# A change to a kernel

A Trainium2 kernel in raw Bass. Each change is traced through the code before it is run; then its result is given, and at the end why.

## The inputs

From the reference program:

~~~python
D_MODEL = 2048
BATCH = 1
SEQ = 128
DEPTH = 1
DEC_BATCH = 1
DEC_SEQ = 256
PAST_LEN = 128
GRID_W = 64
D_MIX = D_MODEL
GLA_WIDTH = D_MIX // 2
GLA_HEADS = 4
GLA_DV = GLA_WIDTH // GLA_HEADS
GLA_DK = GLA_DV // 2
GLA_KDIM = GLA_HEADS * GLA_DK
GLA_RANK = 16
GLA_TAU = 16.0
GLA_CHUNK = 64
HY_WIDTH = D_MIX - GLA_WIDTH
HY_ORDER = 2
HY_SHORT = 3
HY_BANDS = 16
HY_PE_DIM = 1 + 2 * HY_BANDS
HY_FILTER_HIDDEN = 64
HY_TARGET = 1e-2
HY_FAST_PCT = 0.3
HY_SLOW_PCT = 1.5
N_GROUPS = 4
EXP_PER_GROUP = 4
N_EXPERTS = N_GROUPS * EXP_PER_GROUP
TOP_K_IN_GROUP = 2
D_EXPERT = D_MODEL // 4
N_IN_COLS = 2 * GLA_KDIM + 2 * GLA_WIDTH + 2 * GLA_RANK + (HY_ORDER + 1) * HY_WIDTH
EPS = 1e-6
kernel_name = 'hybrid_gla_hyena_hmoe_diffusion_step'
~~~

The reference program's inputs, by name, type and shape:

~~~text
x_prompt: float32 [1, 128, 2048]
x_sample: float32 [1, 256, 2048]
c: float32 [1, 2048]
state_gla_fwd: float32 [1, 1, 4, 128, 256]
state_gla_bwd: float32 [1, 1, 4, 128, 256]
c_ctx: float32 [2048]
w_ada: float32 [1, 2048, 12288]
b_ada: float32 [1, 12288]
g_pre_mix: float32 [1, 2048]
g_post_mix: float32 [1, 2048]
g_pre_ffn: float32 [1, 2048]
g_post_ffn: float32 [1, 2048]
w_in: float32 [1, 2048, 6176]
w_dec_f: float32 [1, 16, 512]
b_dec_f: float32 [1, 512]
w_dec_b: float32 [1, 16, 512]
b_dec_b: float32 [1, 512]
g_gla: float32 [1, 256]
hy_conv_w: float32 [1, 3, 3072]
hy_conv_b: float32 [1, 3072]
hy_w1: float32 [1, 33, 64]
hy_b1: float32 [1, 64]
hy_w2: float32 [1, 64, 64]
hy_b2: float32 [1, 64]
hy_w3: float32 [1, 64, 4096]
hy_freq: float32 [1, 64]
hy_bias: float32 [1, 2, 1024]
g_hy: float32 [1, 1024]
w_out: float32 [1, 2048, 2048]
w_router_grp: float32 [1, 2048, 4]
b_router_grp: float32 [1, 4]
w_router_exp: float32 [1, 2048, 16]
b_router_exp: float32 [1, 16]
w_exp_gate: float32 [1, 16, 2048, 512]
w_exp_up: float32 [1, 16, 2048, 512]
w_exp_down: float32 [1, 16, 512, 2048]
~~~

## The kernel

This version passes the check below. Parts that the changes do not touch are left out, as marked.

~~~python
import math
from contextlib import ExitStack
import numpy as np
import concourse.bass as bass
from concourse import mybir
F32 = mybir.dt.float32
I32 = mybir.dt.int32
ALU = mybir.AluOpType
ACT = mybir.ActivationFunctionType
AX = mybir.AxisListType
P = 128
D = 2048
KT = D // P
SEQ, DEC = 128, 256
NT = (SEQ + DEC) // P
TOK = NT * P
# ... lines 17 to 25 left out
NG, EPG = 4, 4
NE = NG * EPG
DE = 512
EPS = 1e-6
NCOL = 512
# ... lines 31 to 34 left out
BLK = 64
MAXB = NE + (2 * TOK - 2) // BLK
Y_ROWS = (NE - 1) * BLK + 3 * DEC
# ... lines 38 to 46 left out
def shape_constants():
# ... lines 48 to 54 left out
    for j in range(4):
        total[32 * j + np.arange(NG + NE), np.arange(NG + NE)] = 1
    rows = np.concatenate([np.arange(BLK) - BLK, BLK * np.arange(MAXB + 2), BLK * np.arange(TOK // BLK) + 0.5,
                           np.full(MAXB + 1, TOK / P)])
    rows[BLK + MAXB + 2] = -0.5
    tokens = np.arange(P)[:, None] + P * np.arange(NT)[None, :] - TOK
    lower = (np.arange(P) >= BLK)[:, None]
# ... lines 62 to 69 left out
    base = np.concatenate([ident, tri, sel.reshape(P, 2 * P), total, np.tile(rows, (P, 1)), tokens, lower, shifts, conds.reshape(P, 64)], 1).astype(np.float32)
    masks = np.zeros((P, 2, P), np.int32)
    i = np.arange(P)
    same = (i[:, None] // CHUNK) == (i[None, :] // CHUNK)
    masks[:, 0] = same & (i[:, None] <= i[None, :])
    masks[:, 1] = same & (i[:, None] >= i[None, :])
# ... lines 76 to 78 left out
    back = [m.T / n for m, n in zip(ahead[:2] + ahead, (P, P, 2 * P, 2 * P, 2 * P, 2 * P))]
# ... lines 80 to 83 left out
    for tiles in TILES:
        n = P * len(tiles)
        for a, t in enumerate(tiles):
# ... lines 87 to 89 left out
            pe[:, t * P:(t + 1) * P] = np.concatenate([t01[:, None], np.cos(ang), -np.sin(ang)], 1).T
            decay[:, t] = np.exp(-t01[:, None] * rate.astype(np.float64))
    return dict(k_base=base, k_masks=masks, k_dft=dft.astype(np.float32).reshape(P, -1), k_pe=pe, k_decay=decay)
N_ROWS = BLK + MAXB + 2 + TOK // BLK + MAXB + 1
class Engine:
    def __init__(self, eng, step_sem):
        self.e, self.step, self.n, self.last = eng, step_sem, {}, None
    def op(self, ins, sem=None):
        sem = self.step if sem is None else sem
        ins.then_inc(sem, 1)
        self.n[sem.name] = self.n.get(sem.name, 0) + 1
        self.last = (sem, self.n[sem.name])
# ... lines 102 to 108 left out
AT_GAIN = AT_MOD + 6 * NCOL
# ... lines 110 to 112 left out
def build(nc, T):
    ctx = ExitStack()
    with ctx:
# ... lines 116 to 118 left out
        def S(name):
            if name not in sems:
                sems[name] = ctx.enter_context(nc.semaphore(name))
            return sems[name]
# ... lines 123 to 130 left out
        masks = sb("masks", [P, 2, P], I32)
# ... lines 132 to 141 left out
        tab_i = sb("tab_i", [P, NE + 1], I32)
        idx_i = sb("idx_i", [P, MAXB + 1], I32)
# ... lines 144 to 149 left out
        pos_row = base[:, at_row:at_row + BLK]
        blk_row = base[:, at_row + BLK:at_row + BLK + MAXB + 2]
        over_row = base[:, at_row + BLK + MAXB + 2:at_row + BLK + MAXB + 2 + TOK // BLK]
        none_row = base[:, at_row + N_ROWS - MAXB - 1:at_row + N_ROWS]
        tok_less = base[:, at_row + N_ROWS:at_row + N_ROWS + NT]
        second_half = base[:, at_row + N_ROWS + NT:at_row + N_ROWS + NT + 1]
        shift_rows = base[:, at_row + N_ROWS + NT + 1:at_row + N_ROWS + NT + 33]
        conds = base[:, at_row + N_ROWS + NT + 33:at_row + N_ROWS + NT + 97].rearrange("p (h n) -> p h n", h=2)
        ps = ctx.enter_context(nc.psum_tensor("ps", [P, 8, NCOL], F32))
        def region(start, *shape, rows=P):
            n = int(np.prod(shape))
            assert start + n <= ARENA, (start, n)
            v = arena[0:rows, start:start + n]
# ... lines 163 to 172 left out
        w1s = region(24576, HID, rows=PE_DIM)
        w2s = region(24640, 2 * HID, rows=HID)
        pe_sb = region(24768, TOK, rows=PE_DIM)
        ftmp = region(23552, 2, TOK)
        rowsA = region(25856, P, rows=82)
        rowsB = region(25984, P, rows=96)
# ... lines 179 to 197 left out
        Yb = region(MIX + 3072, NROW, HALF)
        fs = region(MIX + 6144, NT, HALF)
        temps = [fs[:, 0, :], fs[:, 1, :], fs[:, 2, :], region(15104, HALF), region(15616, HALF), region(17920, HALF)]
        odd_rows = [temps[3], ff[:, 1, 1, :]]
        dft = region(MIX + 7680, NTAB, P)
        decay = region(16384, NT, HALF)
        z2 = region(21504, NT, 2, HALF)
        w3 = region(24576, HALF)
        biasr = region(25600, HALF)
        def at(start, *shape, rows=P):
            v = mem[0:rows, start:start + int(np.prod(shape))]
            names = "abc"[:len(shape)]
            return v.rearrange(f"p ({' '.join(names)}) -> p {' '.join(names)}", **dict(zip(names, shape)))
        wq = [at(AT_ARENA + MIX, 8, NCOL), at(AT_ARENA + 2 * MIX + 1024, 8, NCOL)]
        q_shift = at(AT_ARENA + 1536, NCOL)
        scale_sums = at(AT_ARENA + 10240, NCOL)
        wr = at(AT_GAIN, KT, 32)
        br = mem[:, AT_GAIN + 512:AT_GAIN + 512 + NG + NE]
        rt_at = [AT_GAIN + 544]
        rT = hdn[:, :]
        def small(*shape):
            v = at(rt_at[0], *shape)
            rt_at[0] += int(np.prod(shape))
            assert rt_at[0] <= MEM
            return v
        r_log, r_ex, r_grp = small(NT, NG + NE), small(2, NT, 4), small(NT, 4)
        r_t4, r_pri, r_oh = small(NT, 4), small(NT, 4), small(2, NT, 4)
        r_top, r_t1, r_pg, r_m2 = small(NT), small(NT), small(NT), small(NT)
        r_one, r_pair, r_slot = small(2, NT, NE), small(NT, NE), small(NT, NE)
        r_nb, r_end, r_first, r_cmp = small(NE), small(NE), small(NE), small(NE, TOK // BLK)
        r_sl, r_n, r_pos = small(2 * NT), small(2 * NT), small(2 * NT)
        r_step, r_blk, r_tok = small(2 * NT, MAXB + 2), small(2 * NT, MAXB + 1), small(2 * NT, BLK)
# ... lines 230 to 237 stand in the diff
            i = (LOADS_A_EXPERT * e + j) % len(MOE_SLOTS)
            return mem[:, MOE_SLOTS[i]:MOE_SLOTS[i] + SLOT].rearrange("p (k n) -> p k n", k=8 if j < 4 else 2)
        hgT = at(43008, KT, BLK)
        heT = at(43008 + KT * BLK, 4, BLK)
        hg = at(AT_MOD, D // 2)
        he = at(AT_MOD + D, DE, rows=BLK)
        sg = at(AT_GAIN + 512, DE, rows=BLK)
        ysl = at(AT_GAIN + 1024, 2, NCOL)
        yga_at = [MOE_SLOTS[i] + o for i in (6, 7, 8) for o in (0, D)]
        yga = [[at(yga_at[2 * t + r], D) for r in range(2)] for t in range(NT)]
        gate_sb = at(MOE_SLOTS[0], 4, NCOL)
        prompt_gate_sb = at(MOE_SLOTS[0] + D, 4, NCOL)
        ysq = at(MOE_SLOTS[1], 4, NCOL)
# ... lines 251 to 256 stand in the diff
        out_rows = [T["y_prompt"][0], T["y_sample"][0, 0:P], T["y_sample"][0, P:2 * P]]
        uses, used = {}, {b: [] for b in range(8)}
        def nth_read(reader, key):
            names = used[uses[key][0]]
            return sum(reader in uses[k][1] for k in names[:uses[key][2]])
        def wait_read(eng, reader, key):
            eng.wait_ge(S(f"free_{reader}{uses[key][0]}"), nth_read(reader, key))
        def take(pe, bank, key, readers=("dve",)):
            assert key not in uses, key
            if used[bank]:
                for r in uses[used[bank][-1]][1]:
                    wait_read(pe, r, used[bank][-1])
            uses[key] = (bank, readers, len(used[bank]) + 1)
            used[bank].append(key)
        def filled(key):
            return S(f"full{uses[key][0]}")
        def read(eng, key):
            bank, _, nth = uses[key]
            eng.wait_ge(S(f"full{bank}"), nth)
            return bank
        def freed(reader, key):
            return S(f"free_{reader}{uses[key][0]}")
        loads, released = [], []
        def slot_view(slot):
            at_ = SLOT * slot if slot < RING else AT_ARENA + 3 * MIX
            return mem[:, at_:at_ + SLOT]
        def next_slot(pe, src):
            i = len(loads)
            slot = (0, 1, 2, 3, 0, 1, 2, 3, 0, 1, 2, 3, 0, 1, 3, 0)[i] if i < KT else (i - KT + 1) % 2
            nth = 1 + sum(n == slot for n, _ in loads)
            loads.append((slot, src))
            pe.wait_ge(S(f"ring{slot}"), 16 * nth)
# ... lines 289 to 299 left out
        w_ada, w_in, w_out = T["w_ada"][0], T["w_in"][0], T["w_out"][0]
# ... lines 301 to 305 left out
        CHUNKS, PIECES = 16, 8
# ... lines 307 to 314 left out
        def piece_src(n):
            q, a, b = chunk_place(n // PIECES)
            rows = n % PIECES * 2 * P
            cols = q * D + 2 * a * NCOL
            return w_ada[rows:rows + 2 * P, cols:cols + 2 * NCOL].rearrange("(k p) (j c) -> p k j c", p=P, c=NCOL)[
# ... lines 320 to 334 left out
        def _(pe):
# ... lines 336 to 743 left out
            for t in range(NT):
                for s in range(t + 1):
                    m = mm(ps[:, 3, t * NE:(t + 1) * NE], tri if s == t else ones[:, :], r_pair[:, s, :],
# ... lines 747 to 749 left out
            for s in range(NT):
                m = mm(ps[:, 6, 0:NE], ones[:, :], r_pair[:, s, :], start=(s == 0), stop=(s == NT - 1),
# ... lines 752 to 758 left out
            pe.sem_inc(S("x_turns"), 1)
            pe.wait_ge(S("first_rows"), 1)
            for part in range(2):
# ... lines 762 to 764 left out
                if part == 1:
                    pe.wait_ge(S("tables_ready"), 1)
                    end = pe.value_load(tab_i[0:1, 0:1], min_val=1, max_val=MAXB)
                for t in range(NT):
                    if part == 0:
                        wait_read(pe, "act", f"h2{t}3")
                    for a in range(2):
                        cols = h_tm[:, t, (2 * a + part) * NCOL:(2 * a + part + 1) * NCOL]
                        m = mm(ps[BLK * a:BLK * (a + 1), 2 + part, :], r_here[:, t, :], cols, start=(t == 0),
# ... lines 774 to 777 left out
            for a in range(2):
                mm(ps[BLK * a:BLK * (a + 1), 7, 0:MAXB + 1], ones[:, 0:BLK], none_row, start=True, stop=False,
                   skip_group_check=True)
            for i in range(2 * NT):
                for a in range(2):
                    m = mm(ps[BLK * a:BLK * (a + 1), 7, 0:MAXB + 1], r_tok[:, i, :], r_blk[:, i, :], start=False,
                           stop=(i == 2 * NT - 1), skip_group_check=True)
            m.then_inc(filled("index"), 1)
            for j in range(LOADS_A_EXPERT):
                pe.sem_inc(S(f"used{j}"), 1)
            pe.wait_ge(S("rows_kept"), 2)
            turn_rows()
            def scatter_rows():
                pe.wait_ge(S("last_rows"), 1)
                take(pe, 6, "scatter", ("act",))
                for t in range(NT):
                    for c in range(2):
                        m = mm(ps[BLK * c:BLK * (c + 1), 6, t * P:(t + 1) * P], r_last[:, t, :], ident[:, :],
# ... lines 796 to 800 left out
            def expert_block(e, b):
                pe.wait_ge(S("he_ready"), b + 1)
                pe.wait_ge(S("x_turned"), b * 2 + 2)
                for kh in range(2):
                    for which in range(2):
                        weights_in(e, 2 * kh + which)
                    for k in range(8):
                        for which in range(2):
                            half = slice(BLK * which, BLK * (which + 1))
# ... lines 810 to 814 left out
                pe.nop(nofuse=True)
                turn_rows()
                pe.wait_ge(S("he_ready"), b + 2)
                pe.nop(nofuse=True)
                for q in range(4):
                    m = tr(ps[:, 1, q * BLK:(q + 1) * BLK], he[:, q:DE:4], ident[0:BLK, 0:BLK])
                m.then_inc(S("he_turns"), 1)
                pe.wait_ge(S("he_turned"), b + 2)
                pe.wait_ge(S("y_read_act"), b + 1)
                pe.wait_ge(S("y_read_dve"), b + 1)
                for kh in range(2):
                    weights_in(e, 4 + kh)
                    for k in range(2):
                        for n in range(4):
                            half = slice(BLK * (n % 2), BLK * (n % 2 + 1))
# ... lines 830 to 834 left out
            for e in range(NE):
                if e > 0:
                    end = pe.value_load(tab_i[0:1, e:e + 1], min_val=1, max_val=MAXB)
                with pe.Fori(first, end) as b:
                    expert_block(e, b)
                first = end
                if e == 0:
                    nblk = pe.value_load(tab_i[0:1, NE - 1:NE], min_val=NE, max_val=MAXB)
# ... lines 843 to 851 left out
            def kept_rows(t, bank):
                for j in range(4):
                    half = slice(BLK * (j % 2), BLK * (j % 2 + 1))
                    m = mm(ps[:, bank + j, :], scat[half, t, :], ysl[half, j // 2, :], start=False, stop=True)
# ... lines 856 to 858 left out
            pe.wait_ge(S("x_turned"), nblk * 2 + 2)
            pe.nop(nofuse=True)
# ... lines 861 to 863 left out
            pe.wait_ge(S("y_read_act"), nblk + 1)
            pe.wait_ge(S("y_read_dve"), nblk + 1)
            pe.nop(nofuse=True)
# ... lines 867 to 878 left out
        def _(sp):
            def small_loads():
                sp.dma_start(base[:, :], T["k_base"]).then_inc(S("in_base"), 16)
                sp.dma_start(rowsA[0:16, :], T["c_ctx"].rearrange("(k p) -> k p", p=P)).then_inc(S("in_rowsA"), 16)
                sp.dma_start(rowsA[16:32, :], T["c"][0].rearrange("(k p) -> k p", p=P)).then_inc(S("in_rowsA"), 16)
                sp.dma_start(rowsA[32:40, :], T["g_hy"][0].rearrange("(k p) -> k p", p=P)).then_inc(S("in_rowsA"), 16)
                sp.dma_start(rowsA[40:42, :], T["g_gla"][0].rearrange("(k p) -> k p", p=P)).then_inc(S("in_rowsA"), 16)
                sp.dma_start(rowsA[42:46, :], T["b_dec_f"][0].rearrange("(k p) -> k p", p=P)).then_inc(S("in_rowsA"), 16)
                sp.dma_start(rowsA[46:50, :], T["b_dec_b"][0].rearrange("(k p) -> k p", p=P)).then_inc(S("in_rowsA"), 16)
                sp.dma_start(rowsA[50:66, :], T["b_ada"][0, SCALE * D:(SCALE + 1) * D].rearrange("(k p) -> k p", p=P)
                             ).then_inc(S("in_rowsA"), 16)
                sp.dma_start(rowsA[66:82, :], T["g_pre_mix"][0].rearrange("(k p) -> k p", p=P)).then_inc(S("in_rowsA"), 16)
# ... lines 891 to 918 left out
            wu, wg, wd = T["w_exp_up"][0], T["w_exp_gate"][0], T["w_exp_down"][0]
# ... lines 920 to 947 left out
            for e in range(NE):
                done = sp.value_load(tab_i[0:1, e:e + 1], min_val=1, max_val=MAXB)
                for j in range(LOADS_A_EXPERT):
                    later = LOADS_A_EXPERT * e + j + len(MOE_SLOTS)
                    if later < LOADS_A_EXPERT * NE:
                        sp.wait_ge(S(f"used{j}"), done + 1)
                        sp.nop(nofuse=True)
# ... lines 955 to 964 left out
        def _(pool):
# ... lines 966 to 979 left out
            bias = T["b_ada"][0].rearrange("(q j n) -> j q n", j=4, n=NCOL)
# ... lines 981 to 985 left out
            for i, name in enumerate(("g_post_mix", "g_pre_ffn", "g_post_ffn")):
                rows = T[name].rearrange("a (j n) -> (a j) n", j=4)
                pool.dma_start(gain[0:P:32, i + 1, :], rows).then_inc(S("in_rows"), 16)
                for g0 in (0, 2):
                    pool.dma_start(gain[32 * g0 + 1:32 * g0 + 64:32, i + 1, :], rows[2 - g0:4 - g0, :]
# ... lines 991 to 996 left out
            for j in range(4):
                r = 32 * j
                pool.dma_start(wdec[r:r + RANK, 0, :], T["w_dec_f"][0]).then_inc(S("in_dec"), 16)
                pool.dma_start(wdec[r + RANK:r + 2 * RANK, 1, :], T["w_dec_b"][0]).then_inc(S("in_dec"), 16)
            pool.dma_start(masks[:, :, :], T["k_masks"]).then_inc(S("in_masks"), 16)
            w3v = T["hy_w3"][0].rearrange("h (d o c) -> h d o c", d=2, o=2)
            def load_w3(hb, o):
                for d in range(2):
                    pool.dma_start(w3[HID * d:HID * (d + 1), :], w3v[:, d, o, hb * HALF:(hb + 1) * HALF]
                                   ).then_inc(S("in_w3"), 16)
            pool.wait_ge(S("hdn_ready"), 1)
            load_w3(0, 0)
            for h in range(HEADS):
                if h == 0:
                    pool.wait_ge(S("ks_ready"), 2)
                else:
                    wait_read(pool, "dve", f"o{h - 1}2")
                for d, name in enumerate(("state_gla_fwd", "state_gla_bwd")):
                    pool.dma_start(Sst[:, d, 2, :], T[name][0, 0, h]).then_inc(S("in_s0"), 16)
                wait_read(pool, "dve", f"upd{h}11")
                for d, name in enumerate(("new_fwd", "new_bwd")):
                    pool.dma_start(T[name][0, 0, h], Sst[:, d, 1, :]).then_inc(S("state_out"), 16)
            wait_read(pool, "dve", "o32")
            wait_read(pool, "act", "o32")
            pool.dma_start(decay, T["k_decay"][:, :, 0:HALF]).then_inc(S("in_decay"), 16)
            pool.dma_start(dft, T["k_dft"].rearrange("p (i m) -> p i m", m=P)).then_inc(S("in_dft"), 16)
            for hb in range(2):
                for o in range(2):
                    ho = 2 * hb + o
                    cols = slice(hb * HALF, (hb + 1) * HALF)
                    if ho > 0:
                        pool.wait_ge(S("taps_read"), ho)
                        load_w3(hb, o)
                        if ho == 2:
                            pool.dma_start(decay, T["k_decay"][:, :, cols]).then_inc(S("in_decay"), 16)
                        pool.wait_ge(S("G_done"), ho)
                    pool.dma_start(biasr, T["hy_bias"][0, o:o + 1, cols].broadcast_to([P, HALF])).then_inc(S("in_bias"), 16)
                    if ho > 0:
                        rows = slice((NE - 1) * BLK + (ho - 1) * DEC, (NE - 1) * BLK + ho * DEC)
                        pool.dma_start(y_dram[rows, :], T["x_sample"][0]).then_inc(S("y_filled"), 16)
            pool.wait_ge(S("in_base"), 16)
            pool.dma_start(y_dram[Y_ROWS:Y_ROWS + 1, :].rearrange("o (r n) -> (o r) n", r=8), base[2:10, 2 * P:4 * P]
                           ).then_inc(S("y_filled"), 16)
            pool.wait_ge(S("mod_ready"), 1)
            pool.dma_start(gate_dram[0].rearrange("(j n) -> j n", j=4), mod[0:P:32, 2, :]).then_inc(S("gate_rows"), 16)
            for g0 in (0, 2):
                pool.dma_start(gate_dram[1].rearrange("(j n) -> j n", j=4)[2 - g0:4 - g0, :],
                               mod[32 * g0 + 1:32 * g0 + 64:32, 2, :]).then_inc(S("gate_rows"), 16)
            wait_read(pool, "dve", "c32")
            for t in range(NT):
                pool.dma_start(x_sb[:, t, :], x_rows[t]).then_inc(S("in_x_again"), 16)
            pool.wait_ge(S("gate_rows"), 48)
            wait_read(pool, "act", "yT17")
            for t in range(NT):
                pool.dma_start(y_sb[:, t, :], gate_dram[COND[t]:COND[t] + 1, :].broadcast_to([P, D])
                               ).then_inc(S("in_gate"), 16)
            g.op(nc.gpsimd.memset(wr, 0.0))
            g.sync()
            wrg, wre = T["w_router_grp"][0], T["w_router_exp"][0]
            pool.dma_start(wr[:, :, 0:NG], wrg.rearrange("(k p) n -> p k n", p=P)).then_inc(S("in_router"), 16)
            pool.dma_start(wr[:, :, NG:NG + NE], wre.rearrange("(k p) n -> p k n", p=P)).then_inc(S("in_router"), 16)
            pool.dma_start(br[:, 0:NG], T["b_router_grp"].broadcast_to([P, NG])).then_inc(S("in_router"), 16)
            pool.dma_start(br[:, NG:NG + NE], T["b_router_exp"].broadcast_to([P, NE])).then_inc(S("in_router"), 16)
            pool.wait_ge(S("mod_ready"), 3)
            pool.dma_start(prompt_gate.rearrange("o (j n) -> (o j) n", j=4), mod[0:P:32, 5, :]
                           ).then_inc(S("prompt_gate_row"), 16)
            pool.wait_ge(S("h_stored"), 16 * NT)
            pool.wait_ge(S("tables_ready"), 1)
            wait_read(pool, "dve", "index")
            nblk = pool.value_load(tab_i[0:1, NE - 1:NE], min_val=NE, max_val=MAXB)
            def fetch(b):
                pool.wait_ge(S("x_turns"), b * 2 + 1)
                pool.nop(nofuse=True)
                nc.gpsimd.tensor_copy(idx_now[:, :], idx_i[:, bass.ds(b, 1)]).then_inc(S("idx_in"), 1)
                pool.wait_ge(S("idx_in"), b)
                pool.nop(nofuse=True)
                pool.indirect_dma_start(out=hg, out_offset=None, in_=half_rows,
                                        in_offset=bass.IndirectOffsetOnAxis(ap=idx_now[:, :], axis=0),
                                        bounds_check=2 * TOK - 1, oob_is_err=False).then_inc(S("x_gathered"), 16)
            def gather_y(index, tiles):
                for t in tiles:
                    for r in range(2):
                        i = r * NT + t
                        pool.indirect_dma_start(out=yga[t][r], out_offset=None, in_=y_dram,
# ... lines 1081 to 1090 stand in the diff
            pool.wait_ge(S("y_stored"), stored * 32 + 1)
            pool.nop(nofuse=True)
            pool.wait_ge(S("slots_split"), 1)
            i = LOADS_A_EXPERT * NE - 2
            pool.wait_ge(S(f"w{i % len(MOE_SLOTS)}"), 16 * (i // len(MOE_SLOTS) + 1))
            gather_y(early_i, ORDER)
            pool.wait_ge(S("prompt_gate_row"), 16)
            pool.wait_ge(S("gates_up"), 1)
            pool.dma_start(prompt_gate_sb.rearrange("p j n -> p (j n)"), prompt_gate.broadcast_to([P, D])
                           ).then_inc(S("in_prompt_gate"), 16)
        @block.scalar
        def _(act):
            a = Engine(act, S("act_step"))
            A = nc.scalar.activation
            def load(dst, src, sem):
                act.dma_start(dst, src).then_inc(S(sem), 16)
            for t in range(NT):
                load(x_sb[:, t, :], x_rows[t], f"in_x{t}")
            load(rowsB[0:72, :], T["hy_conv_w"][0].rearrange("j (m p) -> (j m) p", p=P), "in_rowsB")
            load(rowsB[72:96, :], T["hy_conv_b"][0].rearrange("(m p) -> m p", p=P), "in_rowsB")
            b2, freq = T["hy_b2"].rearrange("a h -> h a"), T["hy_freq"].rearrange("a h -> h a")
            for dst, src in ((w1s, T["hy_w1"][0]), (w2s[:, 0:HID], T["hy_w2"][0]), (w2s[:, HID:2 * HID], T["hy_w2"][0]),
                             (pe_sb, T["k_pe"]), (fcol[0:HID, 0:1], T["hy_b1"].rearrange("a h -> h a")),
                             (fcol[0:HID, 1:2], b2), (fcol[HID:P, 1:2], b2), (fcol[0:HID, 2:3], freq),
                             (fcol[HID:P, 2:3], freq)):
                load(dst, src, "in_mlp")
            wait_read(act, "dve", "colA")
            act.wait_ge(S("sT_zero"), 1)
            for c in range(2):
                a.op(A(sT[:, :, c], colA[:, 16 * c:16 * c + 16], ACT.Silu), S("sT_ready"))
            def squares(src, junk, col):
                a.sync()
                a.op(A(junk, src, ACT.Square, accum_out=stat[:, col:col + 1]))
            def roots(col, n, width):
                a.sync()
                s = stat[:, col:col + n]
                a.op(A(s, s, ACT.Sqrt, bias=stat[:, 62:63], scale=1.0 / width), S("rms"))
# ... lines 1128 to 1286 left out
                roots(28 + t, 1, D)
            for nb in range(4):
                for t in range(NT):
                    key = f"wo{nb}_{t}"
                    b = read(act, key)
                    wait_read(act, "dve", key)
                    a.sync()
                    c = 36 + 4 * t + nb
                    a.op(A(no_use[:, nb * NCOL:(nb + 1) * NCOL], ps[:, b, :], ACT.Square,
                           accum_out=stat[:, c:c + 1]), freed("act", key))
                    if nb == 3:
                        norm_tile(t)
            h_columns2(2)
            b = read(act, "routerT")
            a.op(A(rT, ps[:, b, 0:TOK], ACT.Copy), freed("act", "routerT"))
            def h_rows(t):
                for g in range(4):
                    b = read(act, f"h2{t}{g}")
                    rows = h_tm[:, t, :].rearrange("q (a p k) -> q a p k", a=2, k=8)[:, :, 32 * g:32 * g + 32, :]
                    a.op(A(rows, ps[:, b, :].rearrange("q (p a k) -> q a p k", a=2, k=8), ACT.Copy),
                         freed("act", f"h2{t}{g}"))
            h_rows(0)
            h_rows(1)
            h_rows(2)
            act.wait_ge(S("exp_arg"), 1)
            a.op(A(r_ex.rearrange("p a t e -> p (a t e)"), r_ex.rearrange("p a t e -> p (a t e)"), ACT.Exp), S("exp_done"))
            def turned(value):
                for i in range(2):
                    act.wait_ge(S("x_turns"), value + i)
                    A(hgT.rearrange("p (a k) s -> p k a s", a=2)[:, 4 * i:4 * i + 4],
                      ps[:, 2 + i, :].rearrange("p (k a s) -> p k a s", k=4, a=2), ACT.Copy).then_inc(S("x_turned"), 1)
            for part in range(2):
                act.wait_ge(S("rows_chosen"), part + 1)
                a.op(A(hg[:, part * NCOL:(part + 1) * NCOL], ps[:, 2 + part, :], ACT.Copy), S("rows_kept"))
            act.wait_ge(S("tables_ready"), 1)
            nblk = act.value_load(tab_i[0:1, NE - 1:NE], min_val=NE, max_val=MAXB)
            act.wait_ge(S("y_filled"), 16 * 4)
            stored = act.value_load(tab_i[0:1, NE:NE + 1], min_val=NE - 1, max_val=MAXB - 1)
            act.sem_inc(S("y_read_act"), 1)
            act.sem_inc(S("y_stored"), 1)
            turned(2)
            act.sem_inc(S("silu_table"), 1)
            def silu(b):
                act.wait_ge(S("silu_table"), b + 1)
                A(stat[:, 63:64], ones[:, 0:1], ACT.Silu).then_inc(S("silu_table"), 1)
                act.wait_ge(S("used3"), b + 2)
                act.wait_ge(S("he_ready"), b + 1)
                A(sg, ps[BLK:2 * BLK, 0, :], ACT.Silu).then_inc(S("sg_ready"), 1)
            def keep_rows(b):
                act.wait_ge(S("used5"), b + 2)
                act.wait_ge(S("y_stored"), b * 32 + 1)
                A(ysl[:, 0, :], ps[:, 4, :], ACT.Copy).then_inc(S("y_read_act"), 1)
            act.wait_ge(S("slots_split"), 1)
            with act.Fori(0, stored) as b:
# ... lines 1341 to 1351 stand in the diff
            def keep_gates():
                act.wait_ge(S("gates_up"), 1)
                a.op(A(gate_sb, ps[:, 0:4, :], ACT.Copy), S("gates_kept"))
            silu(stored)
            turned(stored * 2 + 4)
            b = read(act, "scatter")
            a.op(A(scat, ps[:, b, 0:NT * P].rearrange("p (t n) -> p t n", t=NT), ACT.Copy), freed("act", "scatter"))
            weigh(ORDER[0])
            weigh(ORDER[1])
            keep_rows(stored)
            keep_gates()
            weigh(ORDER[2])
            for n, t in enumerate(ORDER):
                for half in range(2):
                    act.wait_ge(S("rows_up"), 2 * n + half + 1)
                    bank = (4 if n % 2 == 0 else 0) + 2 * half
                    c = (48 if half == 0 else 32) + t
                    a.op(A(ysq[:, 2 * half:2 * half + 2, :], ps[:, bank:bank + 2, :], ACT.Square,
                           accum_out=stat[:, c:c + 1]), S("rows_squared"))
                a.sync()
                act.wait_ge(S("rows_mean"), n + 1)
                c = stat[:, 32 + t:33 + t]
                a.op(A(c, c, ACT.Sqrt, bias=stat[:, 52 + t:53 + t], scale=1.0 / D), S("rms"))
            act.wait_ge(S("state_out"), 16 * 2 * HEADS)
        @block.vector
        def _(dve):
            v = Engine(dve, S("dve_step"))
            ve = nc.vector
            rms_n = [0]
            def inverse_roots(col, n):
                rms_n[0] += 1
                dve.wait_ge(S("rms"), rms_n[0])
                v.op(ve.reciprocal(stat[:, col:col + n], stat[:, col:col + n]))
# ... lines 1385 to 1421 left out
            def ada_steps():
                for m in range(CHUNKS):
# ... lines 1424 to 1427 left out
                    for i in range(PIECES):
                        n = PIECES * m + i
                        dve.wait_ge(S(f"piece{n % 4}"), 32 * (n // 4 + 1))
                        for k in range(2):
# ... lines 1432 to 1441 left out
                            if i == PIECES - 1 and k == 1:
                                v.sync()
                                dve.sem_inc(S("chunk_ready"), 1)
# ... lines 1445 to 1563 left out
            def mask_scores(h, t):
                b = read(dve, f"att{h}{t}")
                for d in range(2):
                    v.op(ve.copy_predicated(attm[:, t % 2, d, :], masks[:, d, :], ps[:, b, d * P:(d + 1) * P]),
# ... lines 1568 to 1605 left out
            def filter_sums(ho, meanwhile):
# ... lines 1607 to 1613 left out
                dve.sem_inc(S("taps_read"), 1)
# ... lines 1615 to 1796 left out
            lg = ps[:, b, 0:NT * 32].rearrange("p (t e) -> p t e", e=32)[:, :, 0:NG + NE]
            dve.wait_ge(S("in_router"), 64)
            def step(ins, sem=None):
                v.op(ins, sem)
                v.sync()
            def over(x, n):
                return x.unsqueeze(2).to_broadcast([P, NT, n])
            step(ve.tensor_tensor(r_log, lg, br.unsqueeze(1).to_broadcast([P, NT, NG + NE]), ALU.add), freed("dve", "router"))
            def first_equal(x, out, top):
                step(ve.tensor_tensor(r_t4, x, over(top, 4), ALU.is_equal))
                step(ve.tensor_tensor(r_t4, r_t4, r_pri, ALU.mult))
                step(ve.tensor_reduce(r_t1, r_t4, AX.X, ALU.max))
                step(ve.tensor_tensor(out, r_t4, over(r_t1, 4), ALU.is_equal))
            glog, elog, own = r_log[:, :, 0:NG], r_log[:, :, NG:NG + NE], r_log[:, :, 0:EPG]
            step(ve.tensor_reduce(r_top, glog, AX.X, ALU.max))
            first_equal(glog, r_grp, r_top)
            step(ve.tensor_tensor(r_ex[:, 0], glog, over(r_top, 4), ALU.subtract))
# ... lines 1814 to 1818 left out
            step(ve.tensor_reduce(own, r_sel.rearrange("p t (e g) -> p t e g", g=NG), AX.X, ALU.add))
            step(ve.tensor_reduce(r_top, own, AX.X, ALU.max))
            step(ve.tensor_tensor(r_ex[:, 1], own, over(r_top, 4), ALU.subtract), S("exp_arg"))
            first_equal(own, r_oh[:, 0], r_top)
            step(ve.scalar_tensor_tensor(out=own, in0=r_oh[:, 0], scalar=-3.0e38, in1=own, op0=ALU.mult, op1=ALU.add))
            step(ve.tensor_reduce(r_m2, own, AX.X, ALU.max))
            first_equal(own, r_oh[:, 1], r_m2)
            step(ve.tensor_tensor(r_t4, r_oh[:, 0], r_oh[:, 1], ALU.add))
# ... lines 1827 to 1832 left out
            rank = ps[:, b, 0:NT * NE].rearrange("p (t e) -> p t e", e=NE)
            step(ve.tensor_scalar(r_row[:, 0:NT], rank[:, :, 0], float(-BLK), None, ALU.add))
# ... lines 1835 to 1838 left out
            count = ps[:, b, 0:NE]
            step(ve.tensor_tensor(r_cmp, count.unsqueeze(2).to_broadcast([P, NE, TOK // BLK]),
                                  over_row.unsqueeze(1).to_broadcast([P, NE, TOK // BLK]), ALU.is_gt), freed("dve", "count"))
            step(ve.tensor_reduce(r_nb, r_cmp, AX.X, ALU.add))
            step(ve.tensor_tensor_scan(r_end, ones[:, 0:NE], r_nb, 0.0, ALU.mult, ALU.add))
            v.op(ve.tensor_scalar(tab_i[:, NE:NE + 1], r_end[:, NE - 1:NE], -1.0, None, ALU.add))
            v.op(ve.tensor_copy(tab_i[:, 0:NE], r_end), S("tables_ready"))
            dve.sem_inc(S("he_ready"), 1)
            step(ve.tensor_tensor(r_first, r_end, r_nb, ALU.subtract))
            step(ve.scalar_tensor_tensor(out=r_slot, in0=r_first.unsqueeze(1).to_broadcast([P, NT, NE]), scalar=float(BLK),
# ... lines 1849 to 1852 left out
                    v.op(ve.tensor_tensor(r_one[:, r, :, g * EPG:(g + 1) * EPG], r_oh[:, r], gg, ALU.mult))
            v.sync()
            for r in range(2):
                v.op(ve.tensor_tensor(r_one[:, r], r_one[:, r], r_slot, ALU.mult))
            v.sync()
            step(ve.tensor_reduce(r_sl, r_one.rearrange("p r t e -> p (r t) e"), AX.X, ALU.add))
            for i in range(2 * NT):
                v.op(ve.tensor_scalar(r_step[:, i, :], blk_row, r_sl[:, i:i + 1], None, ALU.is_le, ALU.add,
                                      accum_out=r_n[:, i:i + 1]))
            v.sync()
            v.op(ve.tensor_tensor(r_blk, r_step[:, :, 0:MAXB + 1], r_step[:, :, 1:MAXB + 2], ALU.subtract))
            step(ve.scalar_tensor_tensor(out=r_pos, in0=r_n, scalar=-float(BLK), in1=r_sl, op0=ALU.mult, op1=ALU.add))
            for i in range(2 * NT):
                v.op(ve.tensor_scalar(r_tok[:, i, :], pos_row, r_pos[:, i:i + 1], tok_less[:, i % NT:i % NT + 1],
                                      ALU.is_equal, ALU.mult), S("slots_ready") if i == 2 * NT - 1 else None)
            v.op(ve.tensor_scalar(r_first[:, 0:1], r_end[:, NE - 1:NE], float(BLK), float(-BLK), ALU.mult, ALU.add))
            v.sync()
            step(ve.tensor_scalar(r_n, r_sl, r_first[:, 0:1], 1.0, ALU.is_ge, ALU.mult))
            dve.wait_ge(S("exp_done"), 1)
            step(ve.tensor_reduce(r_pg, r_ex[:, 0], AX.X, ALU.add))
            step(ve.reciprocal(r_pg, r_pg))
            step(ve.tensor_reduce(r_top, r_ex[:, 1], AX.X, ALU.max))
            step(ve.tensor_tensor(r_t4, r_ex[:, 1], r_oh[:, 1], ALU.mult))
            step(ve.tensor_reduce(r_m2, r_t4, AX.X, ALU.max))
            step(ve.tensor_tensor(r_t1, r_m2, r_top, ALU.add))
            step(ve.reciprocal(r_t1, r_t1))
            step(ve.tensor_tensor(r_pg, r_pg, r_t1, ALU.mult))
            step(ve.tensor_tensor(wpair[:, 0, :], r_pg, r_top, ALU.mult))
            step(ve.tensor_tensor(wpair[:, 1, :], r_pg, r_m2, ALU.mult))
            step(ve.tensor_tensor(r_share, r_n, wpair.rearrange("p r t -> p (r t)"), ALU.mult))
            for i in range(2 * NT):
                v.op(ve.tensor_scalar(r_last[:, i, :], pos_row, r_pos[:, i:i + 1], r_share[:, i:i + 1],
                                      ALU.is_equal, ALU.mult))
# ... lines 1886 to 1897 stand in the diff
                dve.sem_inc(S(name), 1)
            def hidden(b):
                dve.wait_ge(S("used3"), b + 2)
                dve.wait_ge(S("sg_ready"), b + 1)
                ve.tensor_tensor(he, sg, ps[0:BLK, 0, :], ALU.mult).then_inc(S("he_ready"), 1)
                dve.wait_ge(S("he_turns"), b + 1)
                ve.tensor_copy(heT.rearrange("p k s -> p (k s)"), ps[:, 1, 0:4 * BLK]).then_inc(S("he_turned"), 1)
            def keep_rows(b):
                dve.wait_ge(S("used5"), b + 2)
                dve.wait_ge(S("y_stored"), b * 32 + 1)
                ve.tensor_copy(ysl[:, 1, :], ps[:, 5, :]).then_inc(S("y_read_dve"), 1)
            stored = dve.value_load(tab_i[0:1, NE:NE + 1], min_val=NE - 1, max_val=MAXB - 1)
            with dve.Fori(0, stored) as b:
                hidden(b)
                keep_rows(b)
            def join(n):
                t = ORDER[n]
                dve.wait_ge(S("y_weighed"), n + 1)
                dve.wait_ge(S(f"y_gathered{t}1"), 16)
                y0, y1 = yga[t]
                v.op(ve.scalar_tensor_tensor(out=y0, in0=y1, scalar=wpair[:, 1, t:t + 1], in1=y0, op0=ALU.mult,
                                             op1=ALU.add), S("pairs_joined"))
            def gated(n):
                t = ORDER[n]
                bank = 4 if n % 2 == 0 else 0
                for half in range(2):
                    js = slice(2 * half, 2 * half + 2)
                    dve.wait_ge(S("rows_squared"), 2 * n + half + 1)
                    if half == 0:
                        v.op(ve.tensor_scalar(stat[:, 52 + t:53 + t], stat[:, 48 + t:49 + t], 1.0 / D, EPS, ALU.mult,
                                              ALU.add), S("rows_mean"))
                    if COND[t] == 0:
                        dve.wait_ge(S("in_prompt_gate"), 16)
                        gate = prompt_gate_sb[:, js, :]
                    else:
                        dve.wait_ge(S("gates_kept"), 1)
                        gate = gate_sb[:, js, :]
                    v.op(ve.tensor_tensor(yga[t][1].rearrange("p (j n) -> p j n", j=4)[:, js, :],
                                          ps[:, bank + 2 * half:bank + 2 * half + 2, :], gate, ALU.mult), S("rows_gated"))
            def add_residual(n, parts):
                t = ORDER[n]
                inverse_roots(32 + t, 1)
                for i in range(parts):
                    c = slice(i * (D // parts), (i + 1) * (D // parts))
                    v.op(ve.scalar_tensor_tensor(out=yga[t][0][:, c], in0=yga[t][1][:, c], scalar=stat[:, 32 + t:33 + t],
                                                 in1=x_sb[:, t, c], op0=ALU.mult, op1=ALU.add), S("out_ready"))
            hidden(stored)
            join(0)
            keep_rows(stored)
# ... lines 1947 to 1951 left out
_INS = ["x_prompt", "x_sample", "c", "state_gla_fwd", "state_gla_bwd", "c_ctx", "w_ada", "b_ada", "g_pre_mix",
# ... lines 1953 to 1955 left out
_OUTS = [("y_prompt", (1, SEQ, D)), ("y_sample", (1, DEC, D)), ("new_fwd", (1, 1, HEADS, DK, DV)),
         ("new_bwd", (1, 1, HEADS, DK, DV))]
def kernel(**inputs):
# ... lines 1959 to 1963 left out
    T = {name: nc.dram_tensor("in_" + name, a.shape, mybir.dt.from_np(a.dtype), kind="ExternalInput").ap()
         for name, a in arrays.items()}
    for name, shape in _OUTS:
        T[name] = nc.dram_tensor("out_" + name, shape, F32, kind="ExternalOutput").ap()
    build(nc, T)
    r = run_bass_kernel_spmd(nc, [{"in_" + name: a for name, a in arrays.items()}], core_ids=[0])
    return tuple(r.results[0]["out_" + name] for name, _ in _OUTS)
~~~

## The check

Each version is built for the chip and then run in the instruction-level simulator with its race detector on. The run must end, and the outputs must be finite and agree with the reference within bounds. A version can fail by a data race, a semaphore race, a deadlock, NaN or inf, wrong values, a read of memory that it has not written, or a refusal by the build. The simulator fills memory that was never written with NaN and refuses most reads of bytes that still belong to an earlier tile.

## Change 1, to the kernel above

~~~diff
--- before.py
+++ after.py
@@ -230,8 +230,12 @@
         r_sel = at(rt_at[0], NT, EPG * NG)
         small(NT * EPG * NG)
         r_here = small(NT, BLK)
+        r_done = r_log.rearrange("p t e -> p (t e)")
+        r_quarter, r_place = r_done[:, 0:MAXB + 1], r_done[:, MAXB + 1:MAXB + 2]
         r_share, r_row = small(2 * NT), small(2 * NT)
         r_last = at(AT_GAIN, 2 * NT, BLK)
+        row_i = masks[:, 0, 0:2 * (MAXB + 1)].rearrange("p (b a) -> p b a", a=2)
+        row_now = masks[:, 1, 0:2].rearrange("p (b a) -> p b a", a=2)
         scat = attm.rearrange("p a b c -> p (a b c)")[:, 0:NT * P].rearrange("p (t n) -> p t n", t=NT)
         junk = region(25600, DV)
         def weights(e, j):
@@ -251,6 +255,7 @@
         h_dram = nc.dram_tensor("h_rows", [TOK, D], F32).ap()
         half_rows = h_dram.rearrange("t (a n) -> (t a) n", a=2)
         y_dram = nc.dram_tensor("y_slots", [Y_ROWS + 1, D], F32).ap()
+        y_quarters = y_dram.rearrange("r (q n) -> (r q) n", q=4)
         gate_dram = nc.dram_tensor("gate_rows", [2, D], F32).ap()
         prompt_gate = nc.dram_tensor("prompt_gate", [1, D], F32).ap()
         x_rows = [T["x_prompt"][0], T["x_sample"][0, 0:P], T["x_sample"][0, P:2 * P]]
@@ -1081,10 +1086,26 @@
                                                 in_offset=bass.IndirectOffsetOnAxis(ap=index[:, i:i + 1], axis=0),
                                                 bounds_check=Y_ROWS, oob_is_err=False
                                                 ).then_inc(S(f"y_gathered{t}{r}"), 16)
-            with pool.Fori(1, nblk) as b:
+            def store(b):
+                pool.wait_ge(S("y_read_act"), b + 2)
+                pool.wait_ge(S("y_read_dve"), b + 2)
+                pool.nop(nofuse=True)
+                nc.gpsimd.tensor_copy(row_now[:, :, :], row_i[:, bass.ds(b, 1), :]).then_inc(S("row_in"), 1)
+                pool.wait_ge(S("row_in"), b + 1)
+                pool.nop(nofuse=True)
+                for a in range(2):
+                    pool.indirect_dma_start(out=y_quarters, out_offset=bass.IndirectOffsetOnAxis(ap=row_now[:, 0, a:a + 1], axis=0),
+                                            in_=ysl[:, a, :], in_offset=None, bounds_check=4 * Y_ROWS - 1, oob_is_err=False
+                                            ).then_inc(S("y_stored"), 16)
+            fetch(1)
+            pool.wait_ge(S("y_filled"), 16 * 4)
+            pool.wait_ge(S("rows_placed"), 1)
+            with pool.Fori(2, nblk) as b:
                 fetch(b)
+                store(b - 2)
+            stored = pool.value_load(tab_i[0:1, NE:NE + 1], min_val=NE - 1, max_val=MAXB - 1)
+            store(stored - 1)
             pool.wait_ge(S("in_gate"), 16 * NT)
-            stored = pool.value_load(tab_i[0:1, NE:NE + 1], min_val=NE - 1, max_val=MAXB - 1)
             pool.wait_ge(S("x_gathered"), stored * 16)
             pool.nop(nofuse=True)
             pool.dma_start(gate_dram[1:2, 0:1], gate_dram[0:1, 0:1]).then_inc(S("x_gathered"), 16)
@@ -1341,11 +1362,6 @@
                 silu(b)
                 turned(b * 2 + 4)
                 keep_rows(b)
-                act.wait_ge(S("y_read_act"), b + 2)
-                act.wait_ge(S("y_read_dve"), b + 2)
-                rows = y_dram[bass.ds(b * BLK, BLK), :].rearrange("r (a c n) -> r a c n", a=2, c=2)
-                for c in range(2):
-                    act.dma_start(rows[:, :, c, :], ysl[c * BLK:(c + 1) * BLK, :, :]).then_inc(S("y_stored"), 16)
             def weigh(t):
                 act.wait_ge(S(f"y_gathered{t}0"), 16)
                 a.op(A(yga[t][0], yga[t][0], ACT.Copy, scale=wpair[:, 0, t:t + 1]), S("y_weighed"))
@@ -1886,12 +1902,20 @@
             v.sync()
             v.op(ve.tensor_tensor(r_last[:, 0:NT, :], r_last[:, 0:NT, :], r_last[:, NT:2 * NT, :], ALU.add), S("last_rows"))
             b = read(dve, "index")
+            v.op(ve.tensor_scalar(r_quarter, ps[:, b, 0:MAXB + 1], TOK - 0.5, 65536.0, ALU.is_ge, ALU.mult))
             v.op(ve.tensor_scalar(idx_i[:, :], ps[:, b, 0:MAXB + 1], 2.0, second_half, ALU.mult, ALU.add),
                  freed("dve", "index"))
             step(ve.tensor_scalar(r_row, r_sl, -1.0, float(Y_ROWS), ALU.mult, ALU.add))
             step(ve.tensor_tensor(r_row, r_row, r_n, ALU.mult))
             step(ve.tensor_tensor(r_row, r_row, r_sl, ALU.add))
             step(ve.tensor_copy(early_i[:, :], r_row), S("slots_split"))
+            step(ve.tensor_scalar(r_place, tok_less[:, 0:1], 4.0, 4.0 * TOK, ALU.mult, ALU.add))
+            step(ve.scalar_tensor_tensor(out=r_place, in0=second_half, scalar=1.0 - 4 * BLK, in1=r_place, op0=ALU.mult, op1=ALU.add))
+            step(ve.scalar_tensor_tensor(out=r_quarter, in0=blk_row[:, 0:MAXB + 1], scalar=4.0, in1=r_quarter, op0=ALU.mult,
+                                         op1=ALU.add))
+            for a in range(2):
+                v.op(ve.tensor_scalar(row_i[:, :, a], r_quarter, r_place, 2.0 * a, ALU.add, ALU.add),
+                     S("rows_placed") if a == 1 else None)
             dve.wait_ge(S("tables_ready"), 1)
             nblk = dve.value_load(tab_i[0:1, NE - 1:NE], min_val=NE, max_val=MAXB)
             for name in ("he_turned", "y_read_dve"):
~~~

### Trace

1. Hunks in order.
- Hunk 1: `r_done`, `r_quarter`, `r_place` are views of `r_log`; `row_i` and `row_now` are views of `masks`.
- Hunk 2: `y_quarters` views `y_dram` in quarter rows.
- Hunk 3 (pool): adds `store(b)` with the semaphore `row_in`; peels `fetch(1)`; adds waits on `y_filled` and `rows_placed`; the loop now starts at 2; `store(stored - 1)` follows it.
- Hunk 4 (act): removes two `y_read_*` waits and two stores a block.
- Hunk 5 (dve): adds two index operations on bank "index" and `r_place`, `r_quarter`, `row_i`, with the signal `rows_placed`.

2. Index values. MAXB = 16 + 766 // 64 = 27. The old store put partition p = 64c + s, half a, at row 64b + s, quarter 2a + c, so the quarter row is 256b + 4s + 2a + c = 256b + 4p - 255c + 2a. The new code has `r_place` = 4(p - 384) + 1536 = 4p, plus `second_half` * (1 - 256). `r_quarter` takes 4 * `blk_row` = 256b, and `row_i` adds 2a. For p = 70, b = 3, a = 1: 768 + 280 - 255 + 2 = 795; the old place is row 198, quarter 3, which is 792 + 3 = 795. The values agree.

3. Padding. An unmatched slot sums to TOK = 384, so `is_ge` 383.5 gives 65536 and the index passes `4 * Y_ROWS - 1` = 4 * (960 + 768) - 1 = 6911. With `oob_is_err=False` such a row is skipped. Gathers use real slots or row Y_ROWS, so a skipped row is not needed. The quarter rows named by one scatter are distinct.

4. Shapes. `row_i` takes 2 * 28 = 56 of 128 columns of `masks[:, 0]`; `row_now` takes 2 of `masks[:, 1]`; both are int32. `r_done` has 3 * 20 = 60 columns and needs 29. The index operand is [P, 1], one scatter source is [P, 512], and the Pool copy touches only SBUF. The Trainium skill's DMA page gives indirect DMAs to GpSimd. These close.

5. Counts. `y_read_act` begins at 1 and `keep_rows(0)` makes it 2; `store(0)` waits for 2 on both semaphores. It raises `y_stored` from 1 to 33, and `keep_rows(1)` waits for 33. The loop stores blocks 0 to nblk - 3, and the last call stores `stored - 1` = nblk - 2, so `stored * 32 + 1` is reached. `row_in` is 1 at `store(0)` and b + 1 at `store(b)`.

6. Can `row_now` be overwritten while a scatter reads it? `store(b)` needs `keep_rows(b)`, which waits for `b * 32 + 1`, so both scatters of b - 1 have landed. That also protects `ysl`, and the waits removed from act now stand in `store`.

7. Is there a cycle? `store(0)` follows `fetch(2)`, which needs `x_turns` >= 5. The start gives 1, the first `turn_rows` 3, and block 0's `turn_rows` 5. `keep_rows(1)` then needs `store(0)`. For b = 10, `fetch(10)` needs 21, given by block 8's turn; that needs output reads only of blocks up to 6 or 7, hence stores up to 6, which precede `fetch(9)`. At the end, `fetch(nblk - 1)` needs block nblk - 3's turn. No cycle.

8. `masks` had mask data for `copy_predicated` on DVE, whose later `v.sync()` waits cover those reads before the `row_i` writes. Pool's write of `row_now` comes after `rows_placed`, so it is ordered. `rows_placed` sits on the a = 1 operation; the a = 0 write comes before it in the same FIFO. The four `y_filled` increments are awaited before any scatter. These close.

9. Who else owns the bytes of `r_log`? `rt_at = [AT_GAIN + 544]` and `r_log` is the first `small`, so it covers AT_GAIN + 544 to 603; `r_quarter` is 544 to 571 and `r_place` is 572, on all partitions. `sg = at(AT_GAIN + 512, DE, rows=BLK)` covers AT_GAIN + 512 to 1023 on partitions 0 to 63. They overlap. ACT writes `sg` in `silu(b)`.

10. What orders ACT's first `sg` write after DVE's scratch use? ACT has `act.wait_ge(S("slots_split"), 1)` in front of the loop. DVE raises it on `step(ve.tensor_copy(early_i[:, :], r_row), S("slots_split"))`. Before the change that was the last printed scratch access. The new steps come after it: `r_place` is written twice, `r_quarter` rewritten, and both are read by the two `row_i` operations. `slots_split` does not cover them.

11. Does another wait of `silu(0)` cover them? `silu_table` >= 1 comes from ACT itself. `he_ready` >= 1 comes from `dve.sem_inc(S("he_ready"), 1)` beside `tables_ready`, far earlier. `used3` >= 2 comes from PE block 0, whose entry waits are `he_ready` >= 1 and `x_turned` >= 2; the latter is given by ACT's `turned(2)` before the loop. Weight arrival comes from SP, partly in left-out lines, but `rows_placed` is new and awaited only by pool.

12. Could PE inherit an order from DVE's later signals? The initial `he_turned` and `y_read_dve` increments follow the new operations on DVE, but PE waits for `he_turned` >= 2 only after `he_ready` >= 2, which `hidden(0)` raises after `sg_ready`, hence after the `sg` write. `fetch(1)` precedes pool's `rows_placed` wait, so `x_gathered` carries no order either. Nothing printed orders DVE's reads and writes at AT_GAIN + 544 to 572 with ACT's `sg` write. If ACT were early, `row_i` would also be wrong.

13. Weighing. Indices, counts, the buffer reuse and the scatter order hold. The `r_log` scratch overlapping `sg` past `slots_split` is the one fault found, present in every schedule as a missing order even if DVE usually finishes first. The forecast is a report from the race detector on SBUF between DVE's `r_quarter`/`r_place` and ACT's `sg`.

Verdict before the run: it fails with a data race (chance of passing: 12 in 100).

### Result

The version failed with a data race.

~~~text
RaceCondition: Single-core race (core 0)
WRITE(s_mem) without proper synchronization with prior op READ(s_mem) which is DVE instruction #1236, but this WRITE is only synchronized with DVE instructions through #1231.
Prior Instruction I-8240 : DVE TensorScalarPtr out=[dt.int32@s_masks_set+1:[[256, 128], [2, 28]]] in=[dt.float32@s_mem_set+48672:[[50176, 128], [1, 28]], dt.float32@s_mem_set+48700:[[50176, 128], [1, 1]], 2] op0=AluOpType.add reverse0=False op1=AluOpType.add reverse1=False apply_transpose=False is_tensor_scalar_addr=False is_scalar_tensor_tensor=False is_tensor_tensor_scan=False negate_second_output=False  update:S[rows_placed]++1
Current Instruction I-5974 : ACT Activation wait:S[he_ready]>=R[Activation_tmp_5966] out=[dt.float32@s_mem_set+48640:[[50176, 64], [1, 512]]] in=[dt.float32@ps_set+262144:[[4096, 64], [1, 512]], 0, 1, 0] func=ActivationFunctionType.Silu  update:S[sg_ready]++1
~~~

## Trying a fix

Steps 9 and 10 found it: DVE #1236 reads `r_quarter` at 48672 and `r_place` at 48700, while ACT writes `sg` from 48640, ordered only through #1231, the `slots_split` copy. ACT must also await `rows_placed`; only its loop needs that order.

~~~diff
--- before.py
+++ after.py
@@ -1359,4 +1359,5 @@
                 A(ysl[:, 0, :], ps[:, 4, :], ACT.Copy).then_inc(S("y_read_act"), 1)
             act.wait_ge(S("slots_split"), 1)
+            act.wait_ge(S("rows_placed"), 1)
             with act.Fori(0, stored) as b:
                 silu(b)
~~~

`rows_placed` is raised once, by the last scratch read, so every `sg` write in and after the loop follows it. DVE needs nothing from ACT's loop before that signal, so the wait closes no cycle, and Pool's wait for the same count is unaffected. The remaining risk is hidden behind this report: the detector may object to the two indirect scatters of one block, whose data-dependent quarter rows are disjoint but unordered. A pass is likelier than not. Chance of passing: 80 in 100.

The patched version stopped with an error in the simulator.

~~~text
RuntimeError: Attempt to update semaphore #222 y_stored in software dma but it must start at 0 and instead its value is 1
~~~

### A second try, on top of the first

The race report is gone, so the first cause held; a second fault that it hid now shows. `act.sem_inc(S("y_stored"), 1)` seeds `y_stored` before ACT's loop, and `store(0)` follows `keep_rows(0)`, so the first scatter finds the value 1. Moving the stores from ACT to GpSimd set this off: a software DMA's semaphore must be 0 at first DMA use, as the Trainium skill's DMA page also states. The repair needs a count that starts at 0 and moves only by DMA. `y_filled` does so: Pool's four DMAs bring it to 64, and Pool awaits that before any scatter. Counting the scatters there makes each wait `b * 32 + 64`, keeps its target above 0 at b = 0, and needs no new semaphore. No other Pool DMA printed here signals a seeded semaphore.

~~~diff
--- before.py
+++ after.py
@@ -1097,5 +1097,5 @@
                     pool.indirect_dma_start(out=y_quarters, out_offset=bass.IndirectOffsetOnAxis(ap=row_now[:, 0, a:a + 1], axis=0),
                                             in_=ysl[:, a, :], in_offset=None, bounds_check=4 * Y_ROWS - 1, oob_is_err=False
-                                            ).then_inc(S("y_stored"), 16)
+                                            ).then_inc(S("y_filled"), 16)
             fetch(1)
             pool.wait_ge(S("y_filled"), 16 * 4)
@@ -1110,5 +1110,5 @@
             pool.nop(nofuse=True)
             pool.dma_start(gate_dram[1:2, 0:1], gate_dram[0:1, 0:1]).then_inc(S("x_gathered"), 16)
-            pool.wait_ge(S("y_stored"), stored * 32 + 1)
+            pool.wait_ge(S("y_filled"), stored * 32 + 64)
             pool.nop(nofuse=True)
             pool.wait_ge(S("slots_split"), 1)
@@ -1345,5 +1345,4 @@
             stored = act.value_load(tab_i[0:1, NE:NE + 1], min_val=NE - 1, max_val=MAXB - 1)
             act.sem_inc(S("y_read_act"), 1)
-            act.sem_inc(S("y_stored"), 1)
             turned(2)
             act.sem_inc(S("silu_table"), 1)
@@ -1356,5 +1355,5 @@
             def keep_rows(b):
                 act.wait_ge(S("used5"), b + 2)
-                act.wait_ge(S("y_stored"), b * 32 + 1)
+                act.wait_ge(S("y_filled"), b * 32 + 64)
                 A(ysl[:, 0, :], ps[:, 4, :], ACT.Copy).then_inc(S("y_read_act"), 1)
             act.wait_ge(S("slots_split"), 1)
@@ -1930,5 +1929,5 @@
             def keep_rows(b):
                 dve.wait_ge(S("used5"), b + 2)
-                dve.wait_ge(S("y_stored"), b * 32 + 1)
+                dve.wait_ge(S("y_filled"), b * 32 + 64)
                 ve.tensor_copy(ysl[:, 1, :], ps[:, 5, :]).then_inc(S("y_read_dve"), 1)
             stored = dve.value_load(tab_i[0:1, NE:NE + 1], min_val=NE - 1, max_val=MAXB - 1)
~~~

The first fills find `y_filled` at 0. `store(b)` raises it from 64 + 32b to 96 + 32b, which `keep_rows(b + 1)` awaits; the last store gives `stored * 32 + 64`. Both engines' reads precede `store(b)`, so its increments follow their waits. A left-out wait on `y_stored` would now hang, though none is likely. The detector's view of two unordered scatters into `y_quarters` is still untested. Chance of passing: 73 in 100.

The patched version passed the check.

The patched version passed; it was not run on a chip. It cures both faults and keeps the change whole; ACT's loop now starts only after DVE's index work. The detector raised nothing against the two scatters of a block. In the second try "moves only by DMA" goes beyond the message, which names only the start at 0. "only its loop needs that order" is too narrow: `silu(stored)` after the loop writes `sg` too and is covered by program order. That no left-out line waits for `y_stored` was a guess, which the completed run bears out.

## Why change 1 failed

The first rule comes from the message and the code: a write must be ordered after the last earlier access of the same bytes by another engine, be it a read or a write. Before the change `slots_split` did that, because it followed the last scratch access that is printed.

The run of the first try gives the second rule: a semaphore that a software DMA increments has to stand at 0 when the first such DMA uses it. Before the change ACT issued the stores, and by the Trainium skill's DMA page a DMA from ACT is of the hardware kind. GpSimd's are of the software kind, so moving the stores brought the seeded count under this rule.

On a chip an early Silu would spoil scatter indices, or late DVE writes would spoil `sg`. Whether the timing ever allows it was not run.

The trace in hindsight. Steps 9 and 10 decided the first result, and steps 11 and 12 correctly excluded `he_ready`, `used3` and `x_gathered` as cover.

Step 5 missed the second fault. Its "raises `y_stored` from 1 to 33" is right as arithmetic, but it did not ask whether a scatter from GpSimd may start on a count of 1. Step 13 therefore named one fault where there were two. The race report came first and hid the other.

One detail of step 1 is false: hunk 5 adds only one operation that reads bank "index", the first write of `r_quarter`; the `idx_i` operation beside it was there before. The slip does not touch the verdict. The recount gives MAXB 27, Y_ROWS 1728, bound 6911, quarter row 795, and ten turns to reach `x_turns` 21.

Step 7 rested on the left-out body of `turn_rows`, and step 11 in part on left-out lines for weight arrival. "DVE usually finishes first" in step 13 is a guess about timing. The patched version ran to the end with right values, which bears out the indices and the absence of a cycle in that version, though no run tested either alone.

To carry over. When instructions that use scratch memory are added after the increment that releases that memory, compare the scratch addresses with every later view of the same bytes, and check that the next writer's wait covers the last added access. When a DMA moves to GpSimd, check also that its semaphore is still 0 at the first such DMA, with no seed from an engine.
